# A change to a kernel

A Trainium2 kernel in Tile for eight cores. Each change is traced through the code before it is run; then its result is given, and at the end why.

## The inputs

From the reference program:

~~~python
D_MODEL = 1024
BATCH = 1
SEQ = 256
DEPTH = 2
POOL_WINDOWS = (2, 4, 8, 16)
POOL_GROUPS = len(POOL_WINDOWS)
POOL_GROUP_DIM = D_MODEL // POOL_GROUPS
POOL_WIDTH = POOL_GROUPS * POOL_GROUP_DIM
ATTN_GROUPS = ((128, 1), (512, 4), (2048, 16))
HEADS_PER_GROUP = 4
N_HEADS = HEADS_PER_GROUP * len(ATTN_GROUPS)
HEAD_DIM = D_MODEL // 8
ATTN_WIDTH = N_HEADS * HEAD_DIM
ATTN_OUT = HEADS_PER_GROUP * HEAD_DIM
Q_BLOCK = 64
NEG_INF = -1e30
N_BUCKETS = 32
MAX_DISTANCE = 1024
D_FF = ((8 * D_MODEL // 3 + 255) // 256) * 256
CONV_WIDTH = 3
EPS = 1e-6
SPLITS = [int(s) for s in np.cumsum([POOL_WIDTH, ATTN_WIDTH, ATTN_WIDTH, ATTN_WIDTH, D_MODEL])]
IN_WIDTH = POOL_WIDTH + 3 * ATTN_WIDTH + 2 * D_MODEL
kernel_name = "hybrid_pool_dilated_attn_convffn_encoder"
_drawn_inputs = setup_float32
def setup_float32(seed: int = 0) -> dict:
    key = jax.random.key(0)
    ks = jax.random.split(key, 16)
    f32 = jnp.float32
    def nrm(k, shape, scale):
        return jax.random.normal(k, shape, f32) * scale
    return {
        "x": nrm(ks[0], (BATCH, SEQ, D_MODEL), 1.0),
        "w_in": nrm(ks[1], (DEPTH, D_MODEL, IN_WIDTH), D_MODEL ** -0.5),
        "w_pool": nrm(ks[2], (DEPTH, POOL_GROUPS, POOL_GROUP_DIM, POOL_GROUP_DIM), POOL_GROUP_DIM ** -0.5),
        "pool_scale": 1.0 + nrm(ks[3], (DEPTH, POOL_WIDTH), 0.02),
        "w_a": nrm(ks[4], (DEPTH, POOL_WIDTH, D_MODEL), POOL_WIDTH ** -0.5),
        "w_b": nrm(ks[5], (DEPTH, ATTN_OUT, D_MODEL), ATTN_OUT ** -0.5),
        "w_o": nrm(ks[6], (DEPTH, D_MODEL, D_MODEL), D_MODEL ** -0.5),
        "norm1": 1.0 + nrm(ks[7], (DEPTH, D_MODEL), 0.02),
        "norm2": 1.0 + nrm(ks[8], (DEPTH, D_MODEL), 0.02),
        "w_up": nrm(ks[9], (DEPTH, D_MODEL, 2 * D_FF), D_MODEL ** -0.5),
        "conv_w": nrm(ks[10], (DEPTH, CONV_WIDTH, D_FF), CONV_WIDTH ** -0.5),
        "conv_b": nrm(ks[11], (DEPTH, D_FF), 0.01),
        "w_down": nrm(ks[12], (DEPTH, D_FF, D_MODEL), D_FF ** -0.5),
        "rel_bias": nrm(ks[13], (N_BUCKETS, N_HEADS), 0.2),
        "norm_f": 1.0 + nrm(ks[14], (D_MODEL,), 0.02),
    }
def setup_float32(seed=0):
    import zlib
    import numpy as np
    out = dict(_drawn_inputs(seed))
    spreads = {}
    factors = {'pool_scale': 4.464,
     'norm1': 3.899,
     'norm2': 2.82,
     'conv_b': 8.0,
     'rel_bias': 3.55,
     'norm_f': 2.887}
    for name, (base, spread) in spreads.items():
        noise = np.random.default_rng([zlib.crc32(name.encode()), seed]).standard_normal(out[name].shape)
        drawn = base * np.exp(spread * noise) if base else spread * noise
        out[name] = __import__('jax').numpy.asarray(drawn.astype(out[name].dtype))
    for name, factor in factors.items():
        out[name] = (out[name] * factor).astype(out[name].dtype)
    return out
def setup_inputs():
    return {k: jnp.asarray(v).astype(jnp.bfloat16) for k, v in setup_float32(0).items()}
~~~

## The kernel

This version passes the check below. Lines that stand in the diff are not repeated here, as marked.

~~~python
import numpy as np
import ml_dtypes
import concourse.bass as bass
from concourse import mybir
A = mybir.ActivationFunctionType
OP = mybir.AluOpType
AX = mybir.AxisListType
BF = mybir.dt.bfloat16
F32 = mybir.dt.float32
GROUPS = [list(range(8))]
P = 128
S = 256
D = 1024
DFF = 2816
FC = DFF // 8
FT = [(0, 128), (128, 128), (256, 96)]
NEG = -1.0e30
EPS = 1e-6
ALL8 = ("core_a", "core_b", "hbm")
WINDOWS = (2, 4, 8, 16)
def input_shard_spec():
    return {
        "w_pool": (None, ("core_a", "core_b"), None, "hbm"),
        "pool_scale": (None, ALL8),
        "w_a": (None, None, ALL8),
        "w_b": (None, None, ALL8),
        "w_o": (None, ALL8, None),
        "w_down": (None, ALL8, None),
        "conv_w": (None, None, ALL8),
        "conv_b": (None, ALL8),
    }
def _buckets(rel):
    n = -rel
    half = 16
    ret = (n < 0).astype(np.int32) * half
    n = np.abs(n)
    max_exact = 8
    large = max_exact + (np.log(np.maximum(n, 1) / max_exact)
                         / np.log(1024 / max_exact) * (half - max_exact)).astype(np.int32)
    large = np.minimum(large, half - 1)
    return (ret + np.where(n < max_exact, n, large)).astype(np.int32)
def _onehot():
    out = np.zeros((2, 33, 4, 256), np.float32)
    x = np.arange(255) - 127
    for p in range(2):
        ds = [2 * x - p, 2 * x + 1 - p, 2 * x, 2 * x]
        ok = [np.abs(ds[0]) <= 64, np.abs(ds[1]) <= 64, ds[2] % 4 == 0, ds[3] % 16 == 0]
        for b in range(4):
            bk = np.where(ok[b], _buckets(ds[b]), 32)
            out[p, bk, b, np.arange(255)] = 1.0
            out[p, 32, b, 255] = 1.0
    return out.astype(ml_dtypes.bfloat16)
def _pool_mats():
    perm = np.concatenate([np.arange(0, S, 2), np.arange(1, S, 2)])
    out = np.zeros((4, S, S), np.float32)
    i = np.arange(S)
    for g, w in enumerate(WINDOWS):
        lo = np.clip(i - w // 2, 0, S)
        hi = np.clip(i - w // 2 + w, 0, S)
        t = np.zeros((S, S), np.float32)
        for r in range(S):
            t[lo[r]:hi[r], r] = 1.0 / (hi[r] - lo[r])
            t[r, r] -= 1.0
        out[g] = t[perm][:, perm]
    return out.astype(ml_dtypes.bfloat16)
def kernel(tc, ins, outs):
    nc = tc.nc
    out = outs[0]
    ident_np = np.eye(P, dtype=np.float32).astype(ml_dtypes.bfloat16)
    c_id = nc.inline_tensor(ident_np, name="c_id")
    c_anti = nc.inline_tensor(np.ascontiguousarray(ident_np[::-1]), name="c_anti")
    c_hot = nc.inline_tensor(_onehot(), name="c_hot")
    c_pool = nc.inline_tensor(_pool_mats(), name="c_pool")
# ... lines 74 to 79 stand in the diff
        tc.sbuf_pool(name="wt", bufs=1) as wp,
        tc.sbuf_pool(name="sb", bufs=1) as sb,
        tc.sbuf_pool(name="tmp", bufs=2) as tmp,
        tc.sbuf_pool(name="xb", bufs=2) as xb,
        tc.psum_pool(name="ps", bufs=8) as pp,
        tc.tile_pool(name="dr", bufs=1, space=bass.MemoryType.DRAM) as drp,
# ... lines 86 to 170 stand in the diff
            for b in range(2):
                blk = b2 * 2 + b
                g = max(0, blk - 1)
# ... lines 174 to 195 stand in the diff
                nc.tensor.matmul(pt[:, j * P:(j + 1) * P], xf[:, j, k * P:(k + 1) * P], diag[:, j, :], start=True, stop=True)
# ... lines 197 to 278 stand in the diff
            ssum = tmp.tile([P, 1], F32, name="ssum")
            nc.scalar.activation(pr[:], lg[:], A.Exp, bias=nmx[:], accum_out=ssum[:])
            rsum = tmp.tile([P, 1], F32, name="rsum")
            nc.vector.reciprocal(rsum[:], ssum[:])
            dg = tmp.tile([P, P], BF, name="dg")
# ... lines 284 to 300 stand in the diff
            pT = tmp.tile([P, 4, P], BF, name="pT")
            nc.vector.tensor_copy(pT[:], pt[:].rearrange("p (b t) -> p b t", b=4))
            zp = ps()
            for j in range(2):
                for ct in range(2):
                    nc.tensor.matmul(zp[:, j * P:(j + 1) * P], us[:, ct, j * P:(j + 1) * P], WPO[l][:, ct, :], start=(ct == 0), stop=(ct == 1))
            zs = tmp.tile([P, 2, P], BF, name="zs")
            nc.scalar.copy(zs[:], zp[:, 0:256].rearrange("p (c t) -> p c t", c=2))
            po = ps()
            for b in range(4):
                nc.tensor.matmul(po[:, 0:P], vv[:, b, :], pT[:, b, :], start=(b == 0), stop=(b == 3))
            at = tmp.tile([P, P], BF, name="at")
            nc.vector.tensor_copy(at[:], po[:, 0:P])
            po2 = ps()
# ... lines 315 to 391 stand in the diff
            eng.dma_start(out=ov[two].rearrange("a i d -> i a d"), in_=fin[:, 4 * two:4 * two + 4, :])
~~~

## The check

Each version is built for the chip and then run in the instruction-level simulator with its race detector on. The run must end, and the outputs must be finite and agree with the reference within bounds. A version can fail by a data race, a semaphore race, a deadlock, NaN or inf, wrong values, a read of memory that it has not written, or a refusal by the build. The simulator fills memory that was never written with NaN and refuses most reads of bytes that still belong to an earlier tile. Tile gives a tile its slot at its first write; tiles of one tag take their slots in the order in which the code first writes them, while other ready work may be reordered; a deadlock over slots is found when the kernel is built.

## Change 1, to the kernel above

~~~diff
--- before.py
+++ after.py
@@ -74,6 +74,7 @@
     spid = nc.sync.partition_id()
     sh = nc.sync.snap(spid // 2)
     sp = nc.sync.snap(spid % 2)
+    vp = nc.vector.snap(nc.vector.partition_id() % 2)
     tpid = nc.tensor.partition_id()
     tp1 = nc.tensor.snap(tpid % 2)
     with (
@@ -86,85 +87,106 @@
     ):
         def ps(dt=F32, n=512):
             return pp.tile([P, n], dt, name="ps", tag="ps")
+        gates = {}
+        def gate_on(ins, key):
+            if key and key in gates:
+                tc.add_manual_dep(ins.ins, gates[key], mybir.DependencyInfo(mybir.DependencyClass.Sync, mybir.DependencyReason.DATA), reason="load window")
+            return ins
         ident = wp.tile([P, P], BF, name="ident")
+        anti = wp.tile([P, P], BF, name="anti")
+        rb = wp.tile([33, 3], BF, name="rb")
+        hot = wp.tile([33, 4, 256], BF, name="hot")
+        xf = sb.tile([P, 2, D], BF, name="xf")
+        sm = sb.tile([42, P], BF, name="sm")
+        cwt = sb.tile([8, FC], BF, name="cwt")
+        xo = sb.tile([32, D], BF, name="xo")
+        nc.vector.memset(rb[:], NEG)
+        for j in range(2):
+            nc.sync.dma_start(out=xf[64 * j:64 * j + 64], in_=ins["x"][0].rearrange("(q i two) d -> q i two d", two=2, q=2)[j])
         nc.sync.dma_start(out=ident[:], in_=c_id[:, :])
-        xf = sb.tile([P, 2, D], BF, name="xf")
-        nc.sync.dma_start(out=xf[:], in_=ins["x"][0].rearrange("(i two) d -> i two d", two=2))
-        rb = wp.tile([33, 3], BF, name="rb")
-        nc.vector.memset(rb[:], NEG)
-        for g in range(3):
-            nc.scalar.dma_start(out=rb[0:32, g:g + 1], in_=ins["rel_bias"][:, bass.ds((nc.scalar.partition_id() // 2) + 4 * g, 1)])
-        hot = wp.tile([33, 4, 256], BF, name="hot")
-        nc.sync.dma_start(out=hot[:], in_=c_hot[:, :, :, :].rearrange("a k b x -> k a b x")[:, bass.ds(sp, 1), :, :].rearrange("k a b x -> k (a b) x"))
-        anti = wp.tile([P, P], BF, name="anti")
-        nc.sync.dma_start(out=anti[:], in_=c_anti[:, :])
-        vec = wp.tile([P, 5, 8], BF, name="vec")
-        for l in range(2):
-            nc.scalar.dma_start(out=vec[:, l, :], in_=ins["norm1"][l].rearrange("(k p) -> p k", p=P))
-        for l in range(2):
-            nc.scalar.dma_start(out=vec[:, 2 + l, :], in_=ins["norm2"][l].rearrange("(k p) -> p k", p=P))
-        nc.scalar.dma_start(out=vec[:, 4, :], in_=ins["norm_f"][:].rearrange("(k p) -> p k", p=P))
-        gv = wp.tile([P, 5, 8], F32, name="gv")
-        nc.vector.tensor_copy(gv[:], vec[:])
         WI = [wp.tile([P, 8, 13 * P], BF, name="wi0", tag="wi"), None]
         CQ0, CQ1, CQ2, CK1, CK2, CK0, CV1, CV2, CV0, CU, CGP, CGA = [i * P for i in (0, 1, 2, 3, 4, 5, 6, 7, 8, 9, 11, 12)]
         WPO = [wp.tile([P, 2, P], BF, name=f"wpo{l}") for l in range(2)]
-        PSC = wp.tile([P, 2], BF, name="psc")
-        PSCF = wp.tile([P, 2], F32, name="pscf")
         WA = [wp.tile([P, 8, P], BF, name=f"wa{l}") for l in range(2)]
         WB = [wp.tile([P, 4, P], BF, name=f"wb{l}") for l in range(2)]
         WO = [wp.tile([P, D], BF, name=f"wo{l}") for l in range(2)]
         WU = [wp.tile([P, 8, 2, FC], BF, name=f"wu{l}") for l in range(2)]
         WD = [wp.tile([P, 3, D], BF, name=f"wd{l}") for l in range(2)]
-        CW = [wp.tile([P, 3, 4], F32, name=f"cw{l}") for l in range(2)]
-        CWB = [wp.tile([P, 3, 4], BF, name=f"cwb{l}") for l in range(2)]
         tmat = wp.tile([P, 2, S], BF, name="tmat")
-        def load_win(l, cols, off, width=P):
-            nc.sync.dma_start(
+        def load_win(l, cols, off, width=P, gate=None):
+            gate_on(nc.sync.dma_start(
                 out=WI[l][:, :, cols:cols + width],
-                in_=ins["w_in"][l].rearrange("(k p) f -> p k f", p=P)[:, :, bass.ds(off, width)])
-        def load_in(l):
+                in_=ins["w_in"][l].rearrange("(k p) f -> p k f", p=P)[:, :, bass.ds(off, width)]), gate)
+        def load_qkv(l, lo, hi, gate=None):
             for c, base in ((CQ0, 1024), (CQ1, 1536), (CQ2, 2048), (CK1, 3072), (CK2, 3584), (CK0, 2560),
-                            (CV1, 4608), (CV2, 5120), (CV0, 4096)):
-                load_win(l, c, sh * P + base)
-            load_win(l, CU, sh * 256, 256)
-            if l == 0:
-                nc.sync.dma_start(out=tmat[:], in_=c_pool[:, :, :].rearrange("g (j p) t -> p g j t", p=P)[:, bass.ds(sh, 1), :, :].rearrange("p g j t -> p (g j) t"))
-            nc.sync.dma_start(out=WPO[l][:], in_=ins["w_pool"][l, 0].rearrange("(j p) d -> p j d", p=P))
-            load_win(l, CGP, spid * P + 5632)
-            load_win(l, CGA, spid * P + 6656)
-        def load_mid(l):
-            nc.sync.dma_start(out=WA[l][:], in_=ins["w_a"][l].rearrange("(k p) f -> p k f", p=P))
-            nc.sync.dma_start(out=WB[l][:], in_=ins["w_b"][l].rearrange("(k p) f -> p k f", p=P))
-            nc.sync.dma_start(out=WO[l][:], in_=ins["w_o"][l])
-        def load_ffn(l):
-            for j in range(2):
-                nc.sync.dma_start(out=WU[l][:, :, j, :],
-                                  in_=ins["w_up"][l].rearrange("(k p) f -> p k f", p=P)[:, :, bass.ds(spid * FC + j * DFF, FC)])
+                            (CV1, 4608), (CV2, 5120), (CV0, 4096))[lo:hi]:
+                load_win(l, c, sh * P + base, gate=gate)
+        def load_pool(l, gate=None):
+            load_win(l, CU, sh * 256, 256, gate=gate)
+            gate_on(nc.sync.dma_start(out=WPO[l][:], in_=ins["w_pool"][l, 0].rearrange("(j p) d -> p j d", p=P)), gate)
+        def load_gates(l, gate=None):
+            load_win(l, CGP, spid * P + 5632, gate=gate)
+            load_win(l, CGA, spid * P + 6656, gate=gate)
+        def load_mid(l, gate=None):
+            gate_on(nc.sync.dma_start(out=WA[l][:], in_=ins["w_a"][l].rearrange("(k p) f -> p k f", p=P)), gate)
+            gate_on(nc.sync.dma_start(out=WB[l][:], in_=ins["w_b"][l].rearrange("(k p) f -> p k f", p=P)), gate)
+            gate_on(nc.sync.dma_start(out=WO[l][:], in_=ins["w_o"][l]), gate)
+        def load_up(l, j, gate=None):
+            gate_on(nc.sync.dma_start(out=WU[l][:, :, j, :],
+                                      in_=ins["w_up"][l].rearrange("(k p) f -> p k f", p=P)[:, :, bass.ds(spid * FC + j * DFF, FC)]), gate)
+        def load_down(l, gate=None):
             for i, (o, n) in enumerate(FT):
-                nc.sync.dma_start(out=WD[l][0:n, i, :], in_=ins["w_down"][l, o:o + n, :])
-        def load_small(l):
-            for i, (o, n) in enumerate(FT):
-                nc.scalar.dma_start(out=CWB[l][0:n, i, 0:3], in_=ins["conv_w"][l, :, o:o + n].rearrange("w p -> p w"))
-                nc.scalar.dma_start(out=CWB[l][0:n, i, 3:4], in_=ins["conv_b"][l, o:o + n].rearrange("(p one) -> p one", one=1))
-                nc.vector.tensor_copy(CW[l][0:n, i, :], CWB[l][0:n, i, :])
-        load_in(0)
-        nc.scalar.dma_start(out=PSC[:], in_=ins["pool_scale"][:, :].rearrange("l p -> p l"))
-        nc.vector.tensor_copy(PSCF[:], PSC[:])
-        xo = sb.tile([32, D], BF, name="xo")
+                gate_on(nc.sync.dma_start(out=WD[l][0:n, i, :], in_=ins["w_down"][l, o:o + n, :]), gate)
+        def window_up0():
+            load_down(0, "up0")
+            WI[1] = wp.tile([P, 8, 13 * P], BF, name="wi1", tag="wi")
+            load_qkv(1, 0, 5, "up0")
+        def window_in1():
+            load_qkv(1, 6, 9, "in1")
+            load_pool(1, "in1")
+            load_gates(1, "in1")
+            load_mid(1, "in1")
+        hooks = {
+            "mid0": lambda: load_up(0, 0, "mid0"),
+            "rsm0": lambda: load_up(0, 1, "rsm0"),
+            "up0": window_up0,
+            "rsf0": lambda: load_qkv(1, 5, 6, "rsf0"),
+            "in1": window_in1,
+            "mid1": lambda: load_up(1, 0, "mid1"),
+            "rsm1": lambda: load_up(1, 1, "rsm1"),
+            "up1": lambda: load_down(1, "up1"),
+        }
+        def on_gate(key, ins):
+            gates[key] = ins.ins.name
+            if key in hooks:
+                hooks[key]()
+        load_qkv(0, 0, 1)
+        for g in range(3):
+            nc.sync.dma_start(out=rb[0:32, g:g + 1], in_=ins["rel_bias"][:, bass.ds(sh + 4 * g, 1)])
+        nc.sync.dma_start(out=hot[:], in_=c_hot[:, :, :, :].rearrange("a k b x -> k a b x")[:, bass.ds(sp, 1), :, :].rearrange("k a b x -> k (a b) x"))
+        nc.sync.dma_start(out=anti[:], in_=c_anti[:, :])
+        for i, nm in enumerate(("norm1", "norm2")):
+            nc.sync.dma_start(out=sm[16 * i:16 * i + 16, :], in_=ins[nm][:, :].rearrange("l (k p) -> (l k) p", p=P))
+        nc.sync.dma_start(out=sm[32:40, :], in_=ins["norm_f"][:].rearrange("(k p) -> k p", p=P))
+        nc.sync.dma_start(out=sm[40:42, :], in_=ins["pool_scale"][:, :])
+        load_qkv(0, 1, 6)
+        nc.sync.dma_start(out=cwt[0:6, :], in_=ins["conv_w"][:, :, :].rearrange("l w f -> (l w) f"))
+        nc.sync.dma_start(out=cwt[6:8, :], in_=ins["conv_b"][:, :])
         nc.sync.dma_start(out=xo[:], in_=ins["x"][0].rearrange("(a i two) d -> two a i d", two=2, a=4)[bass.ds(nc.sync.snap(spid // 4), 1), bass.ds(nc.sync.snap(spid % 4), 1), :, :].rearrange("o q i d -> (o q i) d"))
-        load_small(0)
-        load_small(1)
+        load_qkv(0, 6, 9)
+        load_pool(0)
+        nc.sync.dma_start(out=tmat[:], in_=c_pool[:, :, :].rearrange("g (j p) t -> p g j t", p=P)[:, bass.ds(sh, 1), :, :].rearrange("p g j t -> p (g j) t"))
+        load_gates(0)
         load_mid(0)
-        load_ffn(0)
-        WI[1] = wp.tile([P, 8, 13 * P], BF, name="wi1", tag="wi")
-        load_in(1)
-        load_mid(1)
-        load_ffn(1)
         ones = wp.tile([P, P], BF, name="ones")
         nc.vector.memset(ones[:], 1.0)
+        one32 = wp.tile([P, 1], F32, name="one32")
+        nc.vector.memset(one32[:], 1.0)
         eps = wp.tile([P, 1], F32, name="eps")
         nc.vector.memset(eps[:], EPS)
+        scr = wp.tile([P, 1], F32, name="scr")
+        def preload(func):
+            nc.scalar.activation(scr[:], eps[:], func)
         tv = sb.tile([1, 4, 256], BF, name="tv")
         for b2 in range(2):
             pt = ps()
@@ -174,22 +196,32 @@
                 nc.tensor.matmul(pt[0:1, b * 256:(b + 1) * 256], rb[:, g:g + 1], hot[:, blk, :], start=True, stop=True)
             nc.vector.tensor_copy(tv[:, 2 * b2:2 * b2 + 2, :], pt[0:1, :].rearrange("o (b x) -> o b x", b=2))
         tvd = drp.tile([1, 1024], BF, name="tvd")
-        nc.sync.dma_start(out=tvd[:], in_=tv[:].rearrange("o b x -> o (b x)"))
+        nc.gpsimd.dma_start(out=tvd[:], in_=tv[:].rearrange("o b x -> o (b x)"))
         hank = wp.tile([P, 4, P], BF, name="hank")
         base = tvd[:]
         hsrc = bass.AP(tensor=base.tensor, offset=base.offset, ap=[[1, P], [256, 4], [1, P]])
-        nc.sync.dma_start(out=hank[:], in_=hsrc)
+        nc.gpsimd.dma_start(out=hank[:], in_=hsrc)
+        gv = wp.tile([P, 42], F32, name="gv")
+        pt = ps(BF, 1024)
+        nc.tensor.transpose(pt[:, 0:42], sm[:], ident[0:42, 0:42])
+        nc.vector.tensor_copy(gv[:], pt[:, 0:42])
+        cw = wp.tile([P, 3, 8], F32, name="cw")
+        pt = ps(BF, 1024)
+        for i, (o, n) in enumerate(FT):
+            nc.tensor.transpose(pt[0:n, i * 8:(i + 1) * 8], cwt[:, o:o + n], ident[0:8, 0:8])
+            nc.vector.tensor_copy(cw[0:n, i, :], pt[0:n, i * 8:(i + 1) * 8])
         xg0 = sb.tile([P, 2, 8, P], BF, name="xg0")
         diag = sb.tile([P, 2, P], BF, name="diag")
         ssq = sb.tile([P, 2], F32, name="ssq")
-        junk = sb.tile([P, D], BF, name="junk")
+        junk = sb.tile([P, 2, D], BF, name="junk")
         rs = sb.tile([P, 2], F32, name="rs0")
-        for j in range(2):
-            nc.scalar.activation(junk[:], xf[:, j, :], A.Square, accum_out=ssq[:, j:j + 1])
+        nc.scalar.activation(junk[:, 0, :], xf[:, 0, :], A.Square, accum_out=ssq[:, 0:1])
+        nc.vector.scalar_tensor_tensor(junk[:, 1, :], xf[:, 1, :], 1.0, xf[:, 1, :], OP.mult, OP.mult, accum_out=ssq[:, 1:2])
         nc.scalar.activation(rs[:], ssq[:], A.Sqrt, scale=1.0 / D, bias=eps[:])
         nc.vector.reciprocal(rs[:], rs[:])
         for j in range(2):
             nc.vector.tensor_scalar(diag[:, j, :], ident[:], rs[:, j:j + 1], None, OP.mult)
+        preload(A.Tanh)
         for k in range(8):
             pt = ps()
             for j in range(2):
@@ -197,82 +229,107 @@
             dst = xg0[:, :, k, :]
             src = pt[:, 0:256].rearrange("p (j t) -> p j t", j=2)
             if k % 2 == 0:
-                nc.vector.tensor_scalar(dst, src, gv[:, 0, k:k + 1], None, OP.mult)
+                nc.vector.tensor_scalar(dst, src, gv[:, k:k + 1], None, OP.mult)
             else:
-                nc.scalar.activation(dst, src, A.Copy, scale=gv[:, 0, k:k + 1])
+                nc.scalar.activation(dst, src, A.Copy, scale=gv[:, k:k + 1])
         h = sb.tile([P, 256], F32, name="h0")
-        for hb in range(2):
-            pt = ps(BF, 1024)
-            for m in range(4):
-                k = hb * 4 + m
-                nc.tensor.transpose(pt[:, m * 32:(m + 1) * 32], xo[:, k * P:(k + 1) * P], ident[0:32, 0:32])
-            nc.vector.tensor_copy(h[:, hb * P:(hb + 1) * P], pt[:, 0:P])
-        def broadcast(name, src, shape, pat, kind):
-            dst = (sb if name == "fin" else xb).tile(shape, BF, name=name, tag=name[:2])
-            with tc.collective(replica_groups=GROUPS, shared_outs=[dst[:]], sems=1) as cc:
-                (recv,) = cc.sems
-                inc = cc.remote_dma_broadcast_einops(dst[:], src[:], remote_sem=recv, **{kind: pat})
-                cc.wait_inc(recv, inc, acquire=[dst[:]])
-            return dst
-        def reduce_and_norm(tag, part, h, scale, gi):
-            rc = broadcast(f"rc{tag}", part, [P, 8, 256], "R p S f -> S p R f", "rearrange")
-            acc = ps()
-            for r in range(8):
-                nc.tensor.matmul(acc[:, 0:256], ident[:], rc[:, r, :], start=(r == 0), stop=(r == 7))
+        pt = ps(BF, 1024)
+        for k in range(8):
+            nc.tensor.transpose(pt[:, k * 32:(k + 1) * 32], xo[:, k * P:(k + 1) * P], ident[0:32, 0:32])
+        nc.vector.tensor_copy(h[:], pt[:, 0:256])
+        def exchange(name, pieces, kind, pat):
+            dsts = [xb.tile(shape, dt, name=f"{name}{i}", tag=f"{name[:2]}{i}") for i, (shape, dt, _) in enumerate(pieces)]
+            with tc.collective(replica_groups=GROUPS, shared_outs=[d[:] for d in dsts], sems=len(pieces)) as cc:
+                for i, (_, _, fn) in enumerate(pieces):
+                    inc = cc.remote_dma_broadcast_einops(dsts[i][:], fn(), remote_sem=cc.sems[i], **{kind: pat})
+                    cc.wait_inc(cc.sems[i], inc, acquire=[dsts[i][:]])
+            return dsts
+        def residual_norm(tag, parts, h, scale, gi, key, final=False):
+            rcs = exchange(f"rc{tag}", [([P, 8, P], BF, (lambda i=i: parts[i][:].rearrange("p s m t -> p s (m t)"))) for i in range(2)],
+                           "rearrange", "R p S f -> S p R f")
             hn = sb.tile([P, 256], F32, name=f"h{tag}")
-            nc.vector.scalar_tensor_tensor(hn[:], acc[:, 0:256], scale, h[:], OP.mult, OP.add)
             sq = tmp.tile([P, 256], BF, name="sq")
-            nc.scalar.activation(sq[:], hn[:], A.Square)
-            hg = tmp.tile([P, 256], F32, name="hg")
-            nc.vector.tensor_tensor(hg[:].rearrange("p (m t) -> p m t", t=32), hn[:].rearrange("p (m t) -> p m t", t=32),
-                                    gv[:, gi, :].unsqueeze(2).broadcast_to([P, 8, 32]), OP.mult)
+            xs = tmp.tile([P, 2, P], F32 if final else BF, name=f"xs{int(final)}")
             sps = ps()
+            preload(A.Sqrt)
+            for i in range(2):
+                sl = slice(i * P, (i + 1) * P)
+                acc = ps()
+                for r in range(8):
+                    mm = nc.tensor.matmul(acc[:, 0:P], ident[:], rcs[i][:, r, :], start=(r == 0), stop=(r == 7))
+                    if i == 0 and r == 0:
+                        on_gate(key, mm)
+                nc.vector.scalar_tensor_tensor(hn[:, sl], acc[:, 0:P], scale, h[:, sl], OP.mult, OP.add)
+                nc.vector.tensor_tensor(xs[:, i, :].rearrange("p (m t) -> p m t", t=32), hn[:, sl].rearrange("p (m t) -> p m t", t=32),
+                                        gv[:, gi * 8 + 4 * i:gi * 8 + 4 * i + 4].unsqueeze(2).broadcast_to([P, 4, 32]), OP.mult)
+                nc.scalar.activation(sq[:, sl], hn[:, sl], A.Square)
             for m in range(8):
                 nc.tensor.matmul(sps[:, 0:32], ones[:], sq[:, m * 32:(m + 1) * 32], start=(m == 0), stop=(m == 7))
             r_ = tmp.tile([P, 32], F32, name="r_")
             nc.scalar.activation(r_[:], sps[:, 0:32], A.Sqrt, scale=1.0 / D, bias=eps[:])
             nc.vector.reciprocal(r_[:], r_[:])
-            xs = tmp.tile([P, 256], BF, name="xs")
-            nc.vector.tensor_tensor(xs[:].rearrange("p (m t) -> p m t", t=32), hg[:].rearrange("p (m t) -> p m t", t=32),
-                                    r_[:].unsqueeze(1).broadcast_to([P, 8, 32]), OP.mult)
-            return hn, xs
+            if final:
+                return xs, r_
+            pc = [([P, 8, P], BF, (lambda i=i: xs[:, i, :])) for i in range(2)] + [([P, 8, 32], F32, lambda: r_[:])]
+            xr = exchange(f"xr{tag}", pc, "repeat", "R p f -> S p R f")
+            full = lambda k: xr[k // 4][:].rearrange("p r (m t) -> p r m t", t=32)[:, :, k % 4, :]
+            return hn, full, xr, xr[2][:].rearrange("p r t -> p (r t)")
         def partial_out(tag, mms):
-            part = xb.tile([P, 8, 8, 32], BF, name=f"part{tag}", tag="part")
-            for mp in range(4):
-                pt = ps()
-                for i in range(2):
-                    mms(pt[:, i * 256:(i + 1) * 256], mp * 2 + i)
-                for i in range(2):
-                    m = mp * 2 + i
-                    dst = part[:, :, m, :]
-                    src = pt[:, i * 256:(i + 1) * 256].rearrange("p (s t) -> p s t", t=32)
-                    if i == 0:
+            parts = []
+            for hb in range(2):
+                part = xb.tile([P, 8, 4, 32], BF, name=f"part{tag}{hb}", tag=f"part{hb}")
+                for i in range(4):
+                    pt = ps()
+                    mms(pt[:, 0:256], hb * 4 + i)
+                    dst = part[:, :, i, :]
+                    src = pt[:, 0:256].rearrange("p (s t) -> p s t", t=32)
+                    if i % 2 == 0:
                         nc.vector.tensor_copy(dst, src)
                     else:
                         nc.scalar.copy(dst, src)
-            return part
-        def mixer(l, xc, full, h):
+                parts.append(part)
+            return parts
+        def mixer(l, xc, full, rs, h):
             wi = WI[l]
-            def proj_T(dst_ps, col, rhs_of, k8=8):
+            par = lambda k: xc[:, bass.ds(tp1, 1), k, :].rearrange("p o t -> p (o t)")
+            def proj_T(dst_ps, col, rhs_of):
                 for k in range(8):
                     nc.tensor.matmul(dst_ps, wi[:, k, col:col + P], rhs_of(k), start=(k == 0), stop=(k == 7))
-            par = lambda k: xc[:, bass.ds(tp1, 1), k, :].rearrange("p o t -> p (o t)")
+            scale = float(P) ** -0.5
             qT = tmp.tile([P, 3, P], BF, name="qT")
             kT = tmp.tile([P, 4, P], BF, name="kT")
+            if rs is not None:
+                rsc = tmp.tile([P, 2], F32, name="rsc")
+                prs = ps()
+                for j in range(2):
+                    nc.tensor.matmul(prs[:, j:j + 1], rs[0:1, j * P:(j + 1) * P], one32[0:1, :], start=True, stop=True)
+                nc.vector.tensor_copy(rsc[:], prs[:, 0:2])
+                rsp = tmp.tile([P, P], F32, name="rsp")
+                nc.vector.tensor_copy(rsp[:], rs.rearrange("p (j t) -> p j t", j=2)[:, bass.ds(vp, 1), :].rearrange("p j t -> p (j t)"))
+                rscp = tmp.tile([P, 1], F32, name="rscp")
+                nc.vector.tensor_copy(rscp[:], rsc[:, bass.ds(vp, 1)])
             pq = ps()
             for g, c in enumerate((CQ0, CQ1, CQ2)):
                 proj_T(pq[:, g * P:(g + 1) * P], c, par)
-            nc.scalar.activation(qT[:], pq[:, 0:384].rearrange("p (g t) -> p g t", g=3), A.Copy, scale=float(P) ** -0.5)
+            qv = pq[:, 0:384].rearrange("p (g t) -> p g t", g=3)
+            if rs is None:
+                nc.scalar.activation(qT[:], qv, A.Copy, scale=scale)
+            else:
+                nc.vector.scalar_tensor_tensor(qT[:], qv, scale, rsp[:].unsqueeze(1).broadcast_to([P, 3, P]), OP.mult, OP.mult)
             pk = ps()
             proj_T(pk[:, 256:384], CK1, par)
             proj_T(pk[:, 384:512], CK2, par)
             proj_T(pk[:, 0:256], CK0, full)
-            nc.vector.tensor_copy(kT[:], pk[:].rearrange("p (g t) -> p g t", g=4))
+            if rs is None:
+                nc.vector.tensor_copy(kT[:], pk[:].rearrange("p (g t) -> p g t", g=4))
+            else:
+                nc.vector.tensor_tensor(kT[:, 2:4, :], pk[:, 256:512].rearrange("p (g t) -> p g t", g=2), rsp[:].unsqueeze(1).broadcast_to([P, 2, P]), OP.mult)
+                nc.vector.tensor_tensor(kT[:, 0:2, :], pk[:, 0:256].rearrange("p (g t) -> p g t", g=2), rs.rearrange("p (g t) -> p g t", g=2), OP.mult)
             lg = ps()
             nc.tensor.matmul(lg[:], anti[:], hank[:].rearrange("p b x -> p (b x)"), start=True, stop=False)
-            nc.tensor.matmul(lg[:, 0:256], qT[:, 0, :], kT[:, 0:2, :].rearrange("p g t -> p (g t)"), start=False, stop=False)
             nc.tensor.matmul(lg[:, 256:384], qT[:, 1, :], kT[:, 2, :], start=False, stop=False)
-            nc.tensor.matmul(lg[:, 384:512], qT[:, 2, :], kT[:, 3, :], start=False, stop=True)
+            nc.tensor.matmul(lg[:, 384:512], qT[:, 2, :], kT[:, 3, :], start=False, stop=False)
+            nc.tensor.matmul(lg[:, 0:256], qT[:, 0, :], kT[:, 0:2, :].rearrange("p g t -> p (g t)"), start=False, stop=True)
             nmx = tmp.tile([P, 1], F32, name="nmx")
             nc.vector.reduce_max(nmx[:], lg[:], axis=AX.X, negate=True)
             pr = tmp.tile([P, 512], BF, name="pr")
@@ -284,17 +341,25 @@
             nc.vector.tensor_scalar(dg[:], ident[:], rsum[:], None, OP.mult)
             vv = tmp.tile([P, 4, P], BF, name="vv")
             pv = ps()
+            for j in range(2):
+                for k in range(8):
+                    nc.tensor.matmul(pv[:, j * P:(j + 1) * P], xc[:, j, k, :], wi[:, k, CV0:CV0 + P], start=(k == 0), stop=(k == 7))
             for k in range(8):
                 nc.tensor.matmul(pv[:, 256:512], par(k), wi[:, k, CV1:CV1 + 256], start=(k == 0), stop=(k == 7))
-            for j in range(2):
-                for k in range(8):
-                    nc.tensor.matmul(pv[:, j * P:(j + 1) * P], xc[:, j, k, :], wi[:, k, CV0:CV0 + P], start=(k == 0), stop=(k == 7))
-            nc.vector.tensor_copy(vv[:], pv[:].rearrange("p (g t) -> p g t", g=4))
+            if rs is None:
+                nc.scalar.copy(vv[:], pv[:].rearrange("p (g t) -> p g t", g=4))
+            else:
+                for j in range(2):
+                    nc.scalar.activation(vv[:, j, :], pv[:, j * P:(j + 1) * P], A.Copy, scale=rsc[:, j:j + 1])
+                nc.scalar.activation(vv[:, 2:4, :], pv[:, 256:512].rearrange("p (g t) -> p g t", g=2), A.Copy, scale=rscp[:])
             us = tmp.tile([P, 2, 256], BF, name="us")
             pu = ps()
             for j in range(2):
                 proj_T(pu[:, j * 256:(j + 1) * 256], CU + j * P, full)
-            nc.scalar.copy(us[:], pu[:].rearrange("p (j c) -> p j c", j=2))
+            if rs is None:
+                nc.scalar.copy(us[:], pu[:].rearrange("p (j c) -> p j c", j=2))
+            else:
+                nc.vector.tensor_tensor(us[:], pu[:].rearrange("p (j c) -> p j c", j=2), rs.unsqueeze(1).broadcast_to([P, 2, 256]), OP.mult)
             pt = ps()
             for b in range(4):
                 nc.tensor.matmul(pt[:, b * P:(b + 1) * P], pr[:, b * P:(b + 1) * P], dg[:], start=True, stop=True)
@@ -315,77 +380,100 @@
             for j in range(2):
                 nc.tensor.matmul(po2[:, 0:256], zs[:, j, :], tmat[:, j, :], start=(j == 0), stop=(j == 1))
             pot = tmp.tile([P, 256], BF, name="pot")
-            nc.scalar.activation(pot[:], po2[:, 0:256], A.Copy, scale=PSCF[:, l:l + 1])
-            ag_a = broadcast(f"aa{l}", at, [P, 8, P], "R p f -> S p R f", "repeat")
-            ag_p = broadcast(f"ap{l}", pot, [P, 8, 256], "R p f -> S p R f", "repeat")
+            nc.scalar.activation(pot[:], po2[:, 0:256], A.Copy, scale=gv[:, 40 + l:41 + l])
+            ag_a, ag_p = exchange(f"ap{l}", [([P, 8, P], BF, lambda: at[:]), ([P, 8, 256], BF, lambda: pot[:])], "repeat", "R p f -> S p R f")
             tg = tmp.tile([P, 2, 256], BF, name="tg")
             pg = ps()
             for i, c in enumerate((CGP, CGA)):
                 proj_T(pg[:, i * 256:(i + 1) * 256], c, full)
-            nc.scalar.activation(tg[:], pg[:].rearrange("p (j c) -> p j c", j=2), A.Tanh, scale=0.5)
+            gin = pg[:].rearrange("p (j c) -> p j c", j=2)
+            if rs is not None:
+                tgf = tmp.tile([P, 2, 256], BF, name="tgf")
+                nc.vector.tensor_tensor(tgf[:], gin, rs.unsqueeze(1).broadcast_to([P, 2, 256]), OP.mult)
+                gin = tgf[:]
+            nc.scalar.activation(tg[:], gin, A.Tanh, scale=0.5)
             yb = ps()
             for hh in range(4):
-                nc.tensor.matmul(yb[:, 0:256], WB[l][:, hh, :], ag_a[:, 2 * hh:2 * hh + 2, :].rearrange("p r t -> p (r t)"), start=(hh == 0), stop=(hh == 3))
+                mm = nc.tensor.matmul(yb[:, 0:256], WB[l][:, hh, :], ag_a[:, 2 * hh:2 * hh + 2, :].rearrange("p r t -> p (r t)"), start=(hh == 0), stop=(hh == 3))
             t2 = tmp.tile([P, 256], BF, name="t2")
             nc.vector.scalar_tensor_tensor(t2[:], tg[:, 1, :], 1.0, yb[:, 0:256], OP.add, OP.mult)
             ya = ps()
             for k in range(8):
-                nc.tensor.matmul(ya[:, 0:256], WA[l][:, k, :], ag_p[:, k, :], start=(k == 0), stop=(k == 7))
+                mm = nc.tensor.matmul(ya[:, 0:256], WA[l][:, k, :], ag_p[:, k, :], start=(k == 0), stop=(k == 7))
+                if k == 0:
+                    on_gate(f"mid{l}", mm)
             t1 = tmp.tile([P, 256], BF, name="t1")
             nc.vector.scalar_tensor_tensor(t1[:], tg[:, 0, :], 1.0, ya[:, 0:256], OP.add, OP.mult)
             mg = tmp.tile([P, 256], BF, name="mg")
             nc.vector.tensor_tensor(mg[:], t1[:], t2[:], OP.add)
-            part = partial_out(f"m{l}", lambda dst, m: nc.tensor.matmul(dst, WO[l][:, m * P:(m + 1) * P], mg[:], start=True, stop=True))
-            return reduce_and_norm(f"m{l}", part[:].rearrange("p s m t -> p s (m t)"), h, 0.5, 2 + l)
-        def ffn(l, xg, h):
-            acts = []
+            parts = partial_out(f"m{l}", lambda dst, m: nc.tensor.matmul(dst, WO[l][:, m * P:(m + 1) * P], mg[:], start=True, stop=True))
+            return residual_norm(f"m{l}", parts, h, 0.5, 2 + l, f"rsm{l}")
+        def ffn(l, full, rs, h):
+            pas, pgs, acts = [], [], []
+            preload(A.Gelu_apprx_tanh)
             for i, (o, n) in enumerate(FT):
-                pa = ps()
-                for j in range(2):
-                    for k in range(8):
-                        nc.tensor.matmul(pa[0:n, j * 256:(j + 1) * 256], WU[l][:, k, j, o:o + n], xg[:, :, k, :], start=(k == 0), stop=(k == 7))
-                cw = CW[l]
-                w0, w1, w2, cb = (cw[0:n, i, q:q + 1] for q in range(4))
+                pas.append(ps())
+            for kh in range(2):
+                for i, (o, n) in enumerate(FT):
+                    for k in range(4 * kh, 4 * kh + 4):
+                        mm = nc.tensor.matmul(pas[i][0:n, 0:256], WU[l][:, k, 0, o:o + n], full(k), start=(k == 0), stop=(k == 7))
+                        if k == 0 and i == 0:
+                            on_gate(f"up{l}", mm)
+            ges = []
+            for i, (o, n) in enumerate(FT):
+                pg = ps()
+                for k in range(8):
+                    nc.tensor.matmul(pg[0:n, 0:256], WU[l][:, k, 1, o:o + n], full(k), start=(k == 0), stop=(k == 7))
+                pgs.append(pg)
+                pa = pas[i]
+                w0, w1, w2, cb = (cw[0:n, i, q:q + 1] for q in (3 * l, 3 * l + 1, 3 * l + 2, 6 + l))
                 asb = tmp.tile([P, 256], BF, name="asb")
-                nc.scalar.copy(asb[0:n, :], pa[0:n, 0:256])
+                nc.vector.tensor_tensor(asb[0:n, :], pa[0:n, 0:256], rs[0:n, :], OP.mult)
                 cv = tmp.tile([P, 256], F32, name="cv")
-                nc.vector.tensor_scalar(cv[0:n, :], pa[0:n, 0:256], w1, cb, OP.mult, OP.add)
+                nc.scalar.activation(cv[0:n, :], asb[0:n, :], A.Identity, scale=w1, bias=cb)
                 E, O = 0, P
                 nc.vector.scalar_tensor_tensor(cv[0:n, 0:P], asb[0:n, O:O + P], w2, cv[0:n, 0:P], OP.mult, OP.add)
                 nc.vector.scalar_tensor_tensor(cv[0:n, P:256], asb[0:n, E:E + P], w0, cv[0:n, P:256], OP.mult, OP.add)
                 nc.vector.scalar_tensor_tensor(cv[0:n, 1:P], asb[0:n, O:O + P - 1], w0, cv[0:n, 1:P], OP.mult, OP.add)
                 nc.vector.scalar_tensor_tensor(cv[0:n, P:255], asb[0:n, E + 1:E + P], w2, cv[0:n, P:255], OP.mult, OP.add)
-                ge = tmp.tile([P, 256], BF, name="ge")
+                ge = tmp.tile([P, 256], BF, name="ge", bufs=3)
                 nc.scalar.activation(ge[0:n, :], cv[0:n, :], A.Gelu_apprx_tanh)
+                ges.append(ge)
+            for i, (o, n) in enumerate(FT):
+                pgr = tmp.tile([P, 256], BF, name="pgr")
+                nc.vector.tensor_tensor(pgr[0:n, :], pgs[i][0:n, 0:256], rs[0:n, :], OP.mult)
                 ac = sb.tile([P, 256], BF, name=f"ac{l}{i}")
-                nc.vector.tensor_tensor(ac[0:n, :], ge[0:n, :], pa[0:n, 256:512], OP.mult)
+                nc.vector.tensor_tensor(ac[0:n, :], ges[i][0:n, :], pgr[0:n, :], OP.mult)
                 acts.append(ac)
             def mms(dst, m):
                 for i, (o, n) in enumerate(FT):
                     nc.tensor.matmul(dst, WD[l][0:n, i, m * P:(m + 1) * P], acts[i][0:n, :], start=(i == 0), stop=(i == 2))
-            part = partial_out(f"f{l}", mms)
-            return reduce_and_norm(f"f{l}", part[:].rearrange("p s m t -> p s (m t)"), h, 1.0, (1 if l == 0 else 4))
-        for l in range(2):
-            if l == 0:
-                h, xs = mixer(0, xg0, lambda k: xg0[:, :, k, :], h)
-            else:
-                xc = sb.tile([P, 2, 8, P], BF, name="xc")
-                for j in range(2):
-                    src = xg[:, 4 * j:4 * j + 4, :, :].rearrange("p r m t -> p m r t")
-                    dst = xc[:, j, :, :].rearrange("p m (r t) -> p m r t", t=32)
-                    (nc.vector.tensor_copy if j == 0 else nc.scalar.copy)(dst, src)
-                h, xs = mixer(1, xc, lambda k: xg[:, :, k, :], h)
-            xr = broadcast(f"xm{l}", xs, [P, 8, 256], "R p f -> S p R f", "repeat")
-            h, xs = ffn(l, xr[:].rearrange("p r (m t) -> p r m t", t=32), h)
-            if l == 0:
-                xr = broadcast(f"xf{l}", xs, [P, 8, 256], "R p f -> S p R f", "repeat")
-                xg = xr[:].rearrange("p r (m t) -> p r m t", t=32)
+            parts = partial_out(f"f{l}", mms)
+            return residual_norm(f"f{l}", parts, h, 1.0, (1 if l == 0 else 4), f"rsf{l}", final=(l == 1))
+        h, full, xr, rs = mixer(0, xg0, lambda k: xg0[:, :, k, :], None, h)
+        h, full, xr, rs = ffn(0, full, rs, h)
+        xc = sb.tile([P, 2, 8, P], BF, name="xc")
+        for i in range(2):
+            for j in range(2):
+                src = xr[i][:, 4 * j:4 * j + 4, :].rearrange("p r (m t) -> p m r t", t=32)
+                dst = xc[:, j, 4 * i:4 * i + 4, :].rearrange("p m (r t) -> p m r t", t=32)
+                cp = nc.vector.tensor_copy(dst, src)
+                if i == 1 and j == 0:
+                    on_gate("in1", cp)
+        h, full, xr, rs = mixer(1, xc, full, rs, h)
+        xs, r_ = ffn(1, full, rs, h)
+        xn = sb.tile([P, 8, 32], BF, name="xn")
+        nc.vector.tensor_tensor(xn[:], xs[:].rearrange("p i (m t) -> p (i m) t", t=32), r_[:].unsqueeze(1).broadcast_to([P, 8, 32]), OP.mult)
         po = ps(BF, 1024)
         for m in range(8):
-            nc.tensor.transpose(po[0:32, m * P:(m + 1) * P], xs[:, m * 32:(m + 1) * 32], ident[:])
+            nc.tensor.transpose(po[0:32, m * P:(m + 1) * P], xn[:, m, :], ident[:])
         on = sb.tile([32, D], BF, name="on")
-        nc.vector.tensor_copy(on[:], po[0:32, :])
-        fin = broadcast("fin", on, [32, 8, D], "R p f -> S p R f", "repeat")
+        nc.vector.tensor_copy(on[:, 0:512], po[0:32, 0:512])
+        nc.scalar.copy(on[:, 512:1024], po[0:32, 512:1024])
+        fin = sb.tile([32, 8, D], BF, name="fin")
+        with tc.collective(replica_groups=GROUPS, shared_outs=[fin[:]], sems=1) as cc:
+            inc = cc.remote_dma_broadcast_einops(fin[:], on[:], remote_sem=cc.sems[0], repeat="R p f -> S p R f")
+            cc.wait_inc(cc.sems[0], inc, acquire=[fin[:]])
         ov = out[0].rearrange("(a i two) d -> two a i d", two=2, a=4)
         for two in range(2):
             eng = nc.sync if two == 0 else nc.scalar
~~~

### Trace

1. Hunks in order.
 - Hunk 1 adds `vp`, a parity register on the vector engine.
 - Hunk 2 rewrites the loads: `gates`, `hooks`, split loaders, tiles `sm`, `cwt`, `one32`, `scr`, and a late `WI[1]` in tag `wi`.
 - Hunk 3 moves `tvd` and `hank` to the gpsimd queue, builds `gv` and `cw` by PE transpose, and splits the square sums between ACT and DVE.
 - Hunk 4 replaces `broadcast` with multi-piece `exchange`, defers the 1/rms factor as `rs`, and reorders the `lg` matmuls.
 - Hunk 5 reorders `pv` and scales `vv` and `us`.
 - Hunk 6 covers gates, ffn with six live PSUM tiles, `ge` with `bufs=3`, `xc`, and the final output.

2. `vp`: is it the right parity? The tensor side uses `tp1 = tpid % 2` and `vp` is `partition_id() % 2` on the vector engine. Each register is used only by its own engine (`rsp` and `rscp` are DVE copies).

3. Start loads. `xf[64*j:64*j+64]` takes `(q i two)` with q=2: j=0 gives rows 2i+two for i 0..63, j=1 for i 64..127. The layout equals the old one and all 128 partitions are written. `rb` is memset before its three column DMAs, a tracked overwrite; row 32 keeps NEG.

4. `sm` rows: norm1 in 0..15, norm2 in 16..31, norm_f in 32..39, pool_scale (sharded to [2,128]) in 40..41, so all 42 are written. The transpose gives `gv[:, gi*8+k]`. With gi=2+l the slice begins at 16 or 24, gi=1 at 8, gi=4 at 32, and pool scale is `40+l`. Each names the intended vector.
 `cwt` rows are l*3+w and then 6+l; `cw` is read at 3l, 3l+1, 3l+2, 6+l. For i=2, n=96, only rows 0..95 are written and read. The bf16 transposes have 42 and 8 elements, unit step, starting at multiples of 16 bytes. The Trainium skill's PSUM page says even, word-aligned runs land at their own addresses.

5. Is every weight loaded, in code order, before its reader?
 - Layer 0: `load_qkv` 0:1, 1:6, 6:9, then pool, `tmat`, gates and mid stand before the mixer. `WU[0]` j=0 comes at `mid0`, j=1 at `rsm0`, both before ffn 0; `WD[0]` comes at `up0`, before `mms`.
 - Layer 1: slices 0:5 at `up0`, 5:6 at `rsf0`, 6:9 plus pool, gates and mid at `in1`, which fires on the `xc` copy, before mixer 1. `WU[1]` comes at `mid1` and `rsm1`, `WD[1]` at `up1`.
 All nine qkv columns, CU (2P), CGP and CGA fill 13P. `wi = WI[l]` is read at mixer entry, after `WI[1]` is assigned. No column is unwritten.

6. Can the gates or the `wi` slot deadlock? `WI[1]` has its first write at the `up0` hook, after every `WI[0]` reader (the last is the CGA projection in mixer 0), and those readers need no `WI[1]` load. Each gate name belongs to an instruction already traced, so the DMA depends backwards: `mid0` on a `ya` matmul, `rsm0` on the first `acc` matmul. Neither producer needs a load gated on it or on a later key. For example `rsf0` needs `WD[0]`, gated on `up0`, whose matmul needs `WU[0]` j=0, gated on `mid0`. The chain goes strictly back.

7. `tvd` to `hank`, now gpsimd. The queue never ordered these DMAs; the DMA page says a shared queue does not order a read after a write. Both name the DRAM tile's tensor, so Tile's dependency remains. Largest element is 127+768+127=1022 of 1024.

8. `scalar_tensor_tensor(junk[:,1,:], xf, 1.0, xf, mult, mult, accum_out=ssq[:,1:2])`: the inputs share quadrant 0, the accumulator is F32. That the accumulator sums is not printed; the Trainium skill does not say for this operation. A residual doubt.

9. `exchange`: one semaphore per piece, each waited for its own increment, every core in the same piece order. Does waiting on piece 0 before sending piece 1 hang? Piece 0 of every core is sent before that core's wait, so all waits can be met. Sources: parts [P,8,128] to [P,8,P]; `xs[:, i, :]` [P,128]; `r_` [P,32] F32 to [P,8,32]. Tags `rc0`, `rc1`, `xr0..2`, `ap0`, `ap1` have constant shapes and dtypes.
 `xr` is made at m0, f0, m1: with two slots, m1 takes m0's, whose last reader is ffn 0.

10. Numerics of the deferred norm. `xs = hn*g`, `r_` per token, `rs` in order (r t) = two*128+a*32+i, the same order as `full(k)`, which picks piece k//4, m=k%4.
 - q: times `rsp`. k: columns 256:512 by `rsp`, 0:256 by `rs`.
 - v has tokens on partitions. `prs[:, j]` is a K=1 fp32 product of `rs[0:1,...]` with one; the second start clears bits only, leaving column 0's data. `rsc[:, j]` scales full blocks, `rscp` the parity blocks.
 - `us` and `tgf` scale by `rs` on the free axis.
 - ffn: both `asb` and `pgr` multiply by `rs[0:n]`; the conv runs on already scaled values, and `cv` uses ACT Identity with w1 and cb. The four shifts are unchanged.
 No consumer misses its factor. `lg` opens with a start over 512 columns, then three accumulations on disjoint ranges.

11. DVE operands: every `tensor_tensor` on PSUM has the other input in SBUF (`rsp`, `rs`), within the one-PSUM-input limit. All start at partition 0.

12. PSUM slots: ffn holds `pas` 3 and `pgs` 3, six of eight. Do the interleaved `kh` groups clear each other's bits? For i=0,1,2 at k=0 the starts are in three different banks; k=4..7 continues without start. A zero region is one bank, so the open sums survive. `sps` is first written after both `acc`, so it holds no slot early.

13. `ge` needs three live tiles: `ges` at i=0,1,2 before the second loop, and `bufs=3` covers that. `asb`, `cv` and `pgr` are done within a trip, two slots enough.

14. End. DVE reads `po[0:32, 0:512]` and ACT 512:1024 of the same bank (1024 bf16 = 2 KiB). Could they collide? The PSUM page makes even two reads an error, but Tile serialises two engines on one bank of one tensor. `xn` order (i m) t matches m=0..7. `xc`: i=1, j=0 fills k=4..7 of parity 0; four copies cover it.

15. Space: xb per slot goes from 22528 to 19456 bytes, about −6 KiB for two; sb grows about 3.5 KiB (`junk`, `sm`, `cwt`, `xn`) and tmp about 4.5 KiB (`rsp`, `tgf`, `xs1`, `pgr`, third `ge`, less `hg`). Net growth is about 2 KiB on a rough total of 200 KiB against about 208, so it appears to fit.

16. Preloads read `eps`, memset earlier, and write `scr`, which nobody reads; they run on one engine.

17. Weighing: no fault followed to a failure. The riskiest new access is the reuse of the single `wi` slot for `WI[1]`, closed by its `tile()` call in `window_up0`, after all `WI[0]` readers, with its loads gated on an ffn matmul. Remaining doubts are the accumulator of step 8 and the builder's acceptance of a multi-piece collective. A pass is forecast.

Verdict before the run: it passes the check (chance of passing: 82 in 100).

### Result

The version passed the check.

## Why change 1 passed

A near version read memory that it had not written, or went out of bounds:

~~~text
concourse.bass_interp.WorkerFailure: Worker process crashed during simulation: 1 (exit code 1), 2 (exit code 1), 3 (exit code 1), 4 (exit code 1), 5 (exit code 1), 6 (exit code 1), 7 (exit code 1), 8 (exit code 1)
Worker 1 raised RuntimeError: Attempt to read data for sbuf tensor wd0_140 (id: 25) accessed memory that's uninitialized
(The other workers' errors are in this exception's `raised`, and on stderr.)
~~~

From that version to this one (the hunks that bear on the fault; 2 others are left out):

~~~diff
--- before.py
+++ after.py
@@ -138,4 +138,27 @@
             for i, (o, n) in enumerate(FT):
                 gate_on(nc.sync.dma_start(out=WD[l][0:n, i, :], in_=ins["w_down"][l, o:o + n, :]), gate)
+        def window_up0():
+            load_down(0, "up0")
+            WI[1] = wp.tile([P, 8, 13 * P], BF, name="wi1", tag="wi")
+            load_qkv(1, 0, 5, "up0")
+        def window_in1():
+            load_qkv(1, 6, 9, "in1")
+            load_pool(1, "in1")
+            load_gates(1, "in1")
+            load_mid(1, "in1")
+        hooks = {
+            "mid0": lambda: load_up(0, 0, "mid0"),
+            "rsm0": lambda: load_up(0, 1, "rsm0"),
+            "up0": window_up0,
+            "rsf0": lambda: load_qkv(1, 5, 6, "rsf0"),
+            "in1": window_in1,
+            "mid1": lambda: load_up(1, 0, "mid1"),
+            "rsm1": lambda: load_up(1, 1, "rsm1"),
+            "up1": lambda: load_down(1, "up1"),
+        }
+        def on_gate(key, ins):
+            gates[key] = ins.ins.name
+            if key in hooks:
+                hooks[key]()
         load_qkv(0, 0, 1)
         for g in range(3):
@@ -396,5 +419,5 @@
                         mm = nc.tensor.matmul(pas[i][0:n, 0:256], WU[l][:, k, 0, o:o + n], full(k), start=(k == 0), stop=(k == 7))
                         if k == 0 and i == 0:
-                            gates[f"up{l}"] = mm.ins.name
+                            on_gate(f"up{l}", mm)
             ges = []
             for i, (o, n) in enumerate(FT):
@@ -429,14 +452,5 @@
             return residual_norm(f"f{l}", parts, h, 1.0, (1 if l == 0 else 4), f"rsf{l}", final=(l == 1))
         h, full, xr, rs = mixer(0, xg0, lambda k: xg0[:, :, k, :], None, h)
-        load_up(0, 0, "mid0")
-        load_up(0, 1, "rsm0")
         h, full, xr, rs = ffn(0, full, rs, h)
-        load_down(0, "up0")
-        WI[1] = wp.tile([P, 8, 13 * P], BF, name="wi1", tag="wi")
-        load_qkv(1, 0, 5, "up0")
-        load_qkv(1, 5, 6, "rsf0")
-        load_qkv(1, 6, 9, "in1")
-        load_pool(1, "in1")
-        load_gates(1, "in1")
         xc = sb.tile([P, 2, 8, P], BF, name="xc")
         for i in range(2):
@@ -446,11 +460,7 @@
                 cp = nc.vector.tensor_copy(dst, src)
                 if i == 1 and j == 0:
-                    gates["in1"] = cp.ins.name
-        load_mid(1, "in1")
+                    on_gate("in1", cp)
         h, full, xr, rs = mixer(1, xc, full, rs, h)
-        load_up(1, 0, "mid1")
-        load_up(1, 1, "rsm1")
         xs, r_ = ffn(1, full, rs, h)
-        load_down(1, "up1")
         xn = sb.tile([P, 8, 32], BF, name="xn")
         nc.vector.tensor_tensor(xn[:], xs[:].rearrange("p i (m t) -> p (i m) t", t=32), r_[:].unsqueeze(1).broadcast_to([P, 8, 32]), OP.mult)
~~~

Tile takes dependencies from the order in which the code traces accesses. A load traced after its reader therefore cannot feed that reader. The easiest place to break this was the deferred weights, above all `WD[0]`, which `mms` reads inside `ffn`.

In the near version `load_down(0, "up0")` stood after `h, full, xr, rs = ffn(0, full, rs, h)`. By then `partial_out` had already traced every matmul on `WD[l][0:n, i, m * P:(m + 1) * P]`, with no earlier write. The message names `wd0_140` as uninitialized, which matches. `load_down(1, "up1")` stood after `ffn(1, full, rs, h)` in the same way, so `wd1` likely had the same fault (not run).

In the passing version `on_gate(f"up{l}", mm)` records the gate and at once calls `window_up0`, or the `up1` lambda. The load is thus traced at the first up-projection matmul, ahead of `mms`. The gate is already in `gates` and names an instruction traced before the load, so the dependency points backwards. The same hook first writes `WI[1]`, after every projection that reads `WI[0]`.

The rule that a never-written byte may as a rule not be read comes from the check and the message. The order itself comes from the code.

On a chip. No chip run of this version is shown, and a pass in the simulator leaves that open.

The trace in hindsight. Step 5 decided it: "`WD[0]` comes at `up0`, before `mms`" is exactly what the near version lacked, and step 6 closed the backward gates.

Step 9 is false where it speaks of "waiting on piece 0 before sending piece 1". `cc.wait_inc` here only declares a count and holds no engine; later accesses to the acquired piece wait.

Step 17 is false in "its loads gated on an ffn matmul". Of the twelve `WI[1]` loads, five are gated on `up0`, one on the `rsf0` `acc` matmul, and six on the `in1` vector copy. It is also false in calling the reuse of the `wi` slot new, since the kernel before the change already made `WI[1]` in that tag and passed. Nor does the `tile()` call close it, because a tile takes its slot at its first write, here the first load in `load_qkv(1, 0, 5, "up0")`.

The run settles, for the simulator, step 8's accumulator and the builder's acceptance of `sems=len(pieces)`. Step 15's fit was only a rough total; the build accepted it.

To carry over. When weight loads are deferred behind gates, check that each load is traced after its gate instruction but before the first matmul that reads the tile, including readers inside helper functions.
